# A change to a kernel

A Trainium2 kernel in Tile. Each change is traced through the code before it is run; then its result is given, and at the end why.

## The inputs

From the reference program:

~~~python
D_MODEL = 1024
BATCH = 1
SEQ = 1024
DEPTH = 1
GRID_W = 64
CTX_LEN = 256
N_MIXERS = 2
CONV_WIDTH = 3
GLA_HEADS = 4
GLA_DK_TOT = D_MODEL // 2
GLA_DV_TOT = D_MODEL
GLA_DK = GLA_DK_TOT // GLA_HEADS
GLA_DV = GLA_DV_TOT // GLA_HEADS
GLA_GATE_RANK = 16
GLA_TAU = 16.0
GLA_CHUNK = 64
D_FF = -(-8 * D_MODEL // (3 * 256)) * 256
N_ADA = 6
EPS = 1e-6
kernel_name = "hybrid_conv_gla_diffusion_trunk"
_drawn_inputs = setup_inputs
def setup_inputs(seed: int = 0) -> dict:
    key = jax.random.key(seed)
    ks = jax.random.split(key, 24)
    n_conv = (DEPTH + N_MIXERS - 1) // N_MIXERS
    n_gla = DEPTH // N_MIXERS
    nrm = lambda k, shape, s: jax.random.normal(k, shape, jnp.float32) * s
    d = D_MODEL
    return {
        "x": nrm(ks[0], (BATCH, SEQ, d), 1.0),
        "c": nrm(ks[1], (BATCH, d), 1.0),
        "ctx": nrm(ks[2], (BATCH, CTX_LEN, d), 1.0),
        "c_ctx": nrm(ks[3], (d,), 1.0),
        "ada_w": nrm(ks[4], (DEPTH, d, N_ADA * d), 0.5 * d ** -0.5),
        "ada_b": nrm(ks[5], (DEPTH, N_ADA * d), 0.01),
        "norm1_g": 1.0 + nrm(ks[6], (DEPTH, d), 0.02),
        "norm2_g": 1.0 + nrm(ks[7], (DEPTH, d), 0.02),
        "conv_w_in": nrm(ks[8], (n_conv, d, 3 * d), d ** -0.5),
        "conv_w": nrm(ks[9], (n_conv, CONV_WIDTH, d), CONV_WIDTH ** -0.5),
        "conv_w_out": nrm(ks[10], (n_conv, d, d), d ** -0.5),
        "gla_w_in": nrm(ks[11], (n_gla, d, 2 * GLA_DK_TOT + 2 * GLA_DV_TOT), d ** -0.5),
        "gla_b_r": nrm(ks[12], (n_gla, GLA_DV_TOT), 0.01),
        "gla_w_a1": nrm(ks[13], (n_gla, 2, d, GLA_GATE_RANK), d ** -0.5),
        "gla_w_a2": nrm(ks[14], (n_gla, 2, GLA_GATE_RANK, GLA_DK_TOT), GLA_GATE_RANK ** -0.5),
        "gla_b_a": nrm(ks[15], (n_gla, 2, GLA_DK_TOT), 0.01),
        "gla_norm_g": 1.0 + nrm(ks[16], (n_gla, GLA_DV), 0.02),
        "gla_w_out": nrm(ks[17], (n_gla, GLA_DV_TOT, d), GLA_DV_TOT ** -0.5),
        "ffn_w_in": nrm(ks[18], (DEPTH, d, 2 * D_FF), d ** -0.5),
        "ffn_w_out": nrm(ks[19], (DEPTH, D_FF, d), D_FF ** -0.5),
        "final_g": 1.0 + nrm(ks[20], (d,), 0.02),
    }
def setup_inputs(seed=0):
    import zlib
    import numpy as np
    out = dict(_drawn_inputs(seed))
    spreads = {}
    factors = {'ada_b': 3.418, 'norm1_g': 4.455, 'norm2_g': 34.029, 'final_g': 8.688}
    for name, (base, spread) in spreads.items():
        noise = np.random.default_rng([zlib.crc32(name.encode()), seed]).standard_normal(out[name].shape)
        drawn = base * np.exp(spread * noise) if base else spread * noise
        out[name] = __import__('jax').numpy.asarray(drawn.astype(out[name].dtype))
    for name, factor in factors.items():
        out[name] = (out[name] * factor).astype(out[name].dtype)
    return out
~~~

## The kernel

This version passes the check below.

~~~python
import itertools
from contextlib import ExitStack, nullcontext
import concourse.bass as bass
import concourse.tile as tile
from concourse import mybir
from concourse.masks import make_identity
from concourse._compat import with_exitstack
F32 = mybir.dt.float32
F32R = mybir.dt.float32r
AF = mybir.ActivationFunctionType
ALU = mybir.AluOpType
ENG = mybir.EngineType
P = 128
H = 512
GRID_W = 64
EPS = 1e-6
TERMS = ((0, 0), (0, 1), (1, 0))
@with_exitstack
def trunk_kernel(ctx: ExitStack, tc: tile.TileContext, x, c, ada_w, ada_b, norm1_g, norm2_g,
                 conv_w_in, conv_w, conv_w_out, ffn_w_in, ffn_w_out, final_g, out):
    nc = tc.nc
    x, out = x[0], out[0]
    T, D = x.shape
    KD = D // P
    KH = KD // 2
    NT = T // P
    TH = H // P
    FF = ffn_w_out.shape[1]
    NF = FF // P
    FH = NF // 2
    ada_w = ada_w[0]
    conv_w_in, conv_w_out, conv_w = conv_w_in[0], conv_w_out[0], conv_w[0]
    ffn_w_in, ffn_w_out = ffn_w_in[0], ffn_w_out[0]
    cst = ctx.enter_context(tc.tile_pool(name="cst", bufs=1))
    sb = ctx.enter_context(tc.tile_pool(name="sb", bufs=1))
    dram = ctx.enter_context(tc.tile_pool(name="dram", bufs=1, space=bass.MemoryType.DRAM))
    psp = ctx.enter_context(tc.tile_pool(name="psp", bufs=8, space=bass.MemoryType.PSUM))
    def f(ap):
        return ap.bitcast(F32)
    def t_s(name, shape, dt=F32):
        return sb.tile(shape, dt, name=name, tag="s", bufs=32)
    def t_sr(name, shape):
        return t_s(name, shape, F32R)
    def t_wop(name, shape):
        return sb.tile(shape, F32R, name=name, tag="wop", bufs=8)
    def t_wraw(name, shape):
        return sb.tile(shape, F32, name=name, tag="wraw", bufs=5)
    def t4(name, shape=None):
        return sb.tile(shape or [P, D], F32, name=name, tag="t4", bufs=3)
    def t2(name, shape=None):
        return sb.tile(shape or [P, H], F32, name=name, tag="t2", bufs=6)
    def tiny(name):
        return sb.tile([P, 1], F32, name=name, tag="tiny", bufs=8)
    def bank(name):
        return psp.tile([P, H], F32, name=name, tag="ps")
    def sub(o, a, b):
        return nc.vector.tensor_tensor(o, a, b, op=ALU.subtract)
    def add(o, a, b):
        return nc.vector.tensor_tensor(o, a, b, op=ALU.add)
    def mul(o, a, b):
        return nc.vector.tensor_tensor(o, a, b, op=ALU.mult)
    def split(hi, lo, raw):
        nc.scalar.copy(hi, raw)
        sub(lo, raw, f(hi))
    def in_order(*engines):
        return tc.manual_schedule(engines=set(engines))
    ident = cst.tile([P, P], F32, name="ident")
    ones = cst.tile([P, 1], F32, name="ones")
    mhalf = cst.tile([P, 1], F32, name="mhalf")
    def rows_of(name, vectors):
        rows = t2(name)[:, :P]
        nc.vector.memset(rows, 0.0)
        for r, queue, v in vectors:
            v = v.rearrange("o (k p) -> (o k) p", p=P)
            queue.dma_start(rows[r:r + v.shape[0], :], v)
        return rows
    def columns_of(name, n, rows):
        ps = bank(f"{name}_ps")
        nc.tensor.transpose(ps[:, :P], rows, ident)
        cols = cst.tile([P, n], F32, name=name)
        nc.vector.tensor_copy(cols, ps[:, :n])
        return cols
    R_C, R_G1, R_AB, R_G2, R_CW = 0, KD, 2 * KD, 0, KD
    rows1 = rows_of("rows1", ((R_C, nc.scalar, c), (R_AB, nc.scalar, ada_b), (R_G1, nc.gpsimd, norm1_g)))
    make_identity(nc, ident)
    nc.gpsimd.memset(ones, 1.0)
    nc.gpsimd.memset(mhalf, -0.5)
    rows2 = rows_of("rows2", ((R_G2, nc.gpsimd, norm2_g), (R_CW, nc.gpsimd, conv_w)))
    nc.scalar.activation(rows1[:KD, :], rows1[:KD, :], AF.Silu)
    cols = columns_of("cols", 8 * KD, rows1)
    cs, g1c, ab = cols[:, R_C:R_C + KD], cols[:, R_G1:R_G1 + KD], cols[:, R_AB:]
    ab1 = cst.tile([P, 6 * KD], F32, name="ab1")
    nc.vector.tensor_scalar(ab1, ab, 1.0, None, op0=ALU.add)
    aw = ada_w.rearrange("(k p) (j d) -> p k j d", p=P, j=6)
    class Ada:
        def __init__(self, j0, nj, d0, w, tiles, direct=0, accs=1):
            self.j0, self.d0, self.w = j0, d0, w
            self.name = f"ada{j0}_{d0}"
            self.acc = [t2(f"{self.name}_acc{i}", [P, nj, w]) for i in range(accs)]
            kk = D // (nj * w)
            self.rows = []
            for k0 in range(0, KD, kk):
                raw = next(tiles)(f"{self.name}_w{k0}", [P, kk, nj, w])
                for j in range(nj):
                    self.last_load = nc.sync.dma_start(raw[:, :, j, :], aw[:, k0:k0 + kk, j0 + j, d0:d0 + w]).ins
                self.rows += [raw[:, i] for i in range(kk)]
            self.done, self.upto = 0, KD - direct
        def sums(self, n=KD):
            for k in range(self.done, min(self.done + n, self.upto)):
                acc, by = self.acc[k % len(self.acc)], cs[:, k:k + 1]
                if k < len(self.acc):
                    nc.vector.tensor_scalar(acc, self.rows[k], by, None, op0=ALU.mult)
                else:
                    nc.vector.scalar_tensor_tensor(acc, self.rows[k], by, acc, op0=ALU.mult, op1=ALU.add)
                self.done = k + 1
        def total(self):
            self.ps = []
            for i in range(self.w // P):
                ps = bank(f"{self.name}_ps{i}")
                for j in range(2):
                    parts = [(self.rows[k], cs[:, k:k + 1]) for k in range(self.upto, KD)] + [(acc, ones) for acc in self.acc]
                    for n, (rows, by) in enumerate(parts):
                        nc.tensor.matmul(ps[:, j:j + 1], lhsT=rows[:, j, i * P:(i + 1) * P], rhs=by,
                                         start=n == 0, stop=n == len(parts) - 1)
                self.ps.append(ps)
        def columns(self, g, scale, shift):
            for i, ps in enumerate(self.ps):
                k, j0 = self.d0 // P + i, self.j0
                nc.vector.tensor_scalar(scale[:, k:k + 1], ps[:, 1:2], ab1[:, (j0 + 1) * KD + k:(j0 + 1) * KD + k + 1],
                                        g[:, k:k + 1], op0=ALU.add, op1=ALU.mult)
                nc.vector.tensor_scalar(shift[:, k:k + 1], ps[:, 0:1], ab[:, j0 * KD + k:j0 * KD + k + 1], None, op0=ALU.add)
        def row(self, to):
            ps = bank(f"{self.name}_ps")
            nc.tensor.matmul(ps[0:1, :], lhsT=ones, rhs=self.acc[0][:, 0, :], start=True, stop=True)
            b = t2(f"{self.name}_b")
            nc.gpsimd.dma_start(b[0:1, :], ada_b[0:1, self.j0 * D + self.d0:self.j0 * D + self.d0 + self.w])
            add(b[0:1, :], ps[0:1, :], b[0:1, :])
            nc.gpsimd.dma_start(to[:, self.d0:self.d0 + self.w], b[0:1, :])
    scale1, shift1, scale2, shift2 = [cst.tile([P, KD], F32, name=n) for n in ("scale1", "shift1", "scale2", "shift2")]
    def rstd_of(sums, name):
        ms = tiny(f"{name}_ms")
        nc.gpsimd.tensor_scalar(ms, sums, 1.0 / D, EPS, op0=ALU.mult, op1=ALU.add)
        r = tiny(f"{name}_r")
        nc.gpsimd.tensor_tensor(r, ms, mhalf, op=ALU.pow)
        return r
    QUARTER = {(0, 0): "11", (0, 1): "12", (1, 0): "21", (1, 1): "22"}
    A = {}
    def a_tiles(name, kp):
        A[name, kp] = [t_sr(f"A{name}{s}{kp}", [P, 2, H]) for s in "hl"]
        return A[name, kp]
    def operand(name, kp, raw):
        split(*a_tiles(name, kp), raw)
    xT = [[t_s(f"xT{h}_{kp}", [P, 2, H]) for kp in range(KH)] for h in range(2)]
    class Tokens:
        def __init__(self, t):
            self.t, self.h, self.i, self.ps = t, t // TH, t % TH, {}
            self.x = t_s(f"x{t}", [P, D])
            nc.sync.dma_start(self.x, x[t * P:(t + 1) * P, :])
        def squares(self):
            self.ss = tiny(f"x{self.t}_ss")
            nc.scalar.activation(xT[1][self.i].rearrange("p k t -> p (k t)"), self.x, AF.Square, accum_out=self.ss)
        def rstd(self):
            self.r = rstd_of(self.ss, f"x{self.t}")
        def scale(self):
            if self.h == 0:
                nc.vector.tensor_scalar(self.x, self.x, self.r, None, op0=ALU.mult)
            else:
                nc.scalar.mul(self.x, self.x, self.r)
        def transposes(self, g):
            self.ps[g] = bank(f"xT{self.t}_{g}")
            for i in range(4):
                k = 4 * g + i
                nc.tensor.transpose(self.ps[g][:, i * P:(i + 1) * P], self.x[:, k * P:(k + 1) * P], ident)
        def copies(self, g, vector=(False, False)):
            for kp, vector in zip((2 * g, 2 * g + 1), vector):
                o = xT[self.h][kp][:, :, self.i * P:(self.i + 1) * P]
                src = self.ps[g][:, (kp % 2) * 2 * P:(kp % 2 + 1) * 2 * P].rearrange("p (k t) -> p k t", k=2)
                if vector:
                    nc.vector.tensor_copy(o, src)
                else:
                    nc.scalar.copy(o, src)
    def h_of(k, h):
        hi, lo = A[QUARTER[h, k // KH], k % KH // 2]
        return hi[:, k % 2, :], lo[:, k % 2, :]
    def modulate1(k, h):
        o = xT[h][k // 2][:, k % 2, :]
        nc.scalar.activation(o, o, AF.Identity, scale=scale1[:, k:k + 1], bias=shift1[:, k:k + 1])
        nc.scalar.copy(h_of(k, h)[0], o)
    def low1(k, h):
        hi, lo = h_of(k, h)
        sub(lo, xT[h][k // 2][:, k % 2, :], f(hi))
    C0 = 2
    JS = (2, 1, 0)
    for h in range(1):
        for kp in range(2):
            a_tiles("11", kp), a_tiles("12", kp)
    w0, w0raw, ps0 = [None] * KD, [None] * KD, {}
    def load0(k):
        w0raw[k] = t_wraw(f"w0r_{k}", [P, 3, C0 * P])
        nc.sync.dma_start(w0raw[k], conv_w_in[k * P:(k + 1) * P, :].rearrange("p (j n) -> p j n", j=3)[:, :, :C0 * P])
    def high0(k):
        w0[k] = [(t_sr if k % 2 else t_wop)(f"w0{s}_{k}", [P, 3, C0 * P]) for s in "hl"]
        nc.scalar.copy(w0[k][0], w0raw[k])
    def low0(k):
        sub(w0[k][1], w0raw[k], f(w0[k][0]))
    def term0(k, h, cts=range(C0)):
        for ct in cts:
            for j in JS:
                if k == 0:
                    ps0[ct, j, h] = bank(f"u{ct}_{j}_{h}")
                for i, (wi, hi) in enumerate(TERMS):
                    mm = nc.tensor.matmul(ps0[ct, j, h], lhsT=w0[k][wi][:, j, ct * P:(ct + 1) * P], rhs=h_of(k, h)[hi],
                                          start=(k == 0 and i == 0), stop=(k == KD - 1 and i == 2))
        return mm.ins
    vd = dram.tile([KD, P, T], F32, name="vd")
    def convolve(ct, u, cv):
        cw = [cwc[:, t * KD + ct:t * KD + ct + 1] for t in range(3)]
        nc.scalar.mul(cv, u, cw[1])
        u3 = u.rearrange("p (r w) -> p r w", w=GRID_W)
        cv3 = cv.rearrange("p (r w) -> p r w", w=GRID_W)
        nc.vector.scalar_tensor_tensor(cv3[:, :, 1:], u3[:, :, :-1], cw[0], cv3[:, :, 1:], op0=ALU.mult, op1=ALU.add)
        nc.vector.scalar_tensor_tensor(cv3[:, :, :-1], u3[:, :, 1:], cw[2], cv3[:, :, :-1], op0=ALU.mult, op1=ALU.add)
    def mixed0(ct, h):
        u, cv = [t2(f"{n}{ct}_{h}") for n in ("u", "cv")]
        nc.scalar.copy(u, ps0[ct, 2, h])
        mul(u, ps0[ct, 1, h], u)
        convolve(ct, u, cv)
        mul(cv, ps0[ct, 0, h], cv)
        nc.gpsimd.dma_start(vd[ct, :, h * H:(h + 1) * H], cv)
    class Pair:
        PLAN = {"P1": ("X", "11"), "P6": ("X", "S2"), "P7": ("X", "S3"), "P4": ("X", "22"), "P2": ("Y", "12"),
                "P5": ("Z", "S1"), "P3": ("Z", "S4")}
        def __init__(self, name, columns, tile=t_wop):
            self.name, self.w, self.banks, self.raw = name, {}, {}, []
            for j, src in enumerate(columns):
                raw = t_wraw(f"wr_{name}_{j}", [P, KD, P])
                self.last_load = nc.sync.dma_start(raw, src.rearrange("(k p) n -> p k n", p=P)).ins
                self.raw.append(raw)
            self.weight("P1", self.raw[0][:, :KH, :], tile)
            self.weight("P2", self.raw[0][:, KH:, :], tile)
        def weight(self, pname, raw, tile=t_wop):
            w = self.w[pname] = tile(f"B{pname}_{self.name}", [P, 2, KH, P])
            split(w[:, 0], w[:, 1], raw)
        def weights(self, tile=t_wop):
            (b11, b21), (b12, b22) = [(raw[:, :KH, :], raw[:, KH:, :]) for raw in self.raw]
            sub(b11, b12, b11)
            self.weight("P5", b11, tile)
            self.weight("P3", b22)
            sub(b12, b22, b12)
            sub(b22, b22, b11)
            self.weight("P6", b22, tile)
            self.weight("P7", b12, tile)
            sub(b21, b21, b22)
            self.weight("P4", b21, tile)
        def products(self, *names):
            for name in names:
                into, aname = self.PLAN[name]
                first = into not in self.banks
                if first:
                    self.banks[into] = bank(f"{into}_{self.name}")
                ps, w = self.banks[into], self.w[name]
                for kp in range(2):
                    for kk in range(2):
                        for i, (wi, hi) in enumerate(TERMS):
                            mm = nc.tensor.matmul(ps, lhsT=w[:, wi, 2 * kp + kk, :], rhs=A[aname, kp][hi][:, kk, :],
                                                  start=(first and kp == 0 and kk == 0 and i == 0),
                                                  stop=(kp == 1 and kk == 1 and i == 2),
                                                  skip_group_check=not first)
                self.last_mm = mm.ins
                self.after(name, ps)
        def after(self, name, ps):
            if name == "P1":
                self.e = t4(f"e_{self.name}")
                self.p1, self.u2 = self.e[:, :H], self.e[:, H:]
                nc.scalar.copy(self.p1, ps)
            elif name == "P6":
                nc.scalar.copy(self.u2, ps)
            elif name == "P7":
                self.u3 = t2(f"u3_{self.name}")
                nc.scalar.copy(self.u3, ps)
                self.c22(self.banks["Z"], self.u3)
            elif name == "P2":
                self.c11(ps, self.p1)
            elif name == "P4":
                self.c21(ps)
            elif name == "P3":
                self.c12(ps, self.u2)
                self.finish()
        def finish(self):
            pass
    def in_turn(pairs, between=None):
        prev = None
        for p in itertools.chain(pairs, [None]):
            started = p is not None and "X" in p.banks
            if p is not None:
                if started and "P6" not in p.w:
                    p.weights()
                p.products("P6" if started else "P1")
            if prev is not None:
                prev.products("P4", "P3")
                if between:
                    between(prev)
            if p is not None:
                if "P6" not in p.w:
                    p.weights()
                if "Y" not in p.banks:
                    p.products("P2")
                if not started:
                    p.products("P6")
                p.products("P5", "P7")
            prev = p
    class Mix(Pair):
        def __init__(self, ct, j, prev):
            self.ct, self.j, self.prev = ct, j, prev
            self.o = prev.o if prev else {}
            super().__init__(f"m{ct}_{j}", [conv_w_in[:, j * D + (ct + i) * P:j * D + (ct + i + 1) * P] for i in range(2)],
                             t_sr if ct == C0 and j > 0 else t_wop)
        def to(self, i, h):
            if self.j == 2 and i not in self.o:
                self.o[i] = t_s(f"u{self.ct + i}", [P, 2, H])
            return self.o[i][:, h, :]
        def c11(self, ps, p1):
            if self.j == 2:
                add(self.to(0, 0), ps, p1)
            else:
                add(p1, ps, p1)
                mul(self.to(0, 0), self.to(0, 0), p1)
        def c21(self, ps):
            if self.j == 2:
                nc.scalar.copy(self.to(0, 1), ps)
            else:
                mul(self.to(0, 1), ps, self.to(0, 1))
        def c22(self, ps, u3):
            if self.j == 2:
                add(self.to(1, 1), ps, u3)
            else:
                add(u3, ps, u3)
                mul(self.to(1, 1), self.to(1, 1), u3)
        def c12(self, ps, u2):
            if self.j == 2:
                add(self.to(1, 0), ps, u2)
            else:
                add(u2, ps, u2)
                mul(self.to(1, 0), self.to(1, 0), u2)
        def finish(self):
            if self.j == 1:
                for i in range(2):
                    cv = t_s(f"cv{self.ct + i}", [P, 2, H])
                    convolve(self.ct + i, self.o[i].rearrange("p h t -> p (h t)"), cv.rearrange("p h t -> p (h t)"))
                    self.o[i] = cv
            elif self.j == 0:
                for i in range(2):
                    nc.gpsimd.dma_start(vd[self.ct + i].rearrange("p (h t) -> p h t", h=2), self.o[i])
    def operands(raw):
        s1 = [t_wraw(f"S1_{kp}", [P, 2, H]) for kp in range(2)]
        for kp in range(2):
            add(s1[kp], raw[1][kp], raw[1][kp + 2])
            operand("S1", kp, s1[kp])
        yield
        for kp in range(2):
            sub(raw[1][kp], raw[0][kp], raw[1][kp])
            sub(raw[0][kp], s1[kp], raw[0][kp])
            operand("S2", kp, raw[0][kp])
        yield
        for kp in range(2):
            operand("S3", kp, raw[1][kp])
        yield
        for kp in range(2):
            sub(raw[0][kp + 2], raw[0][kp + 2], raw[0][kp])
            operand("S4", kp, raw[0][kp + 2])
        yield
    def mixes():
        for ct in range(C0, KD, 2):
            p = None
            for j in JS:
                p = Mix(ct, j, p)
                yield p
    with in_order(ENG.SP, ENG.DVE, ENG.Activation, ENG.PE):
        xs = [Tokens(t) for t in range(TH)]
        pieces = []
        for k, n, direct, tiles in ((0, 1, 2, (t_s, t_s)), (1, 1, 0, (t_s, t_s)), (2, 1, 1, (t4, t4)), (3, 1, 1, (t4, t_wraw)),
                                    (4, 2, 1, (t_s,) * 4), (6, 2, 1, (t4, t4, t4, t_wraw))):
            pieces.append((k, n, direct, iter(tiles)))
        started = {}
        def start(i):
            k, n, direct, tiles = pieces[i]
            p = Ada(0, 2, k * P, n * P, tiles, direct, 2)
            p.ks = range(k, k + n)
            for kk in p.ks:
                load0(kk)
                started[kk] = p
        def columns(k):
            started[k].total()
            started[k].columns(g1c, scale1, shift1)
        start(0), start(1)
        p = started[0]
        for i in range(TH):
            xs[i].squares()
            xs[i].rstd()
        for i in range(TH):
            if i == TH - 1:
                p.sums(3)
            xs[i].scale()
            for g in range(2):
                xs[i].transposes(g)
                if i < TH - 1:
                    xs[i].copies(g)
        p.sums()
        high0(0)
        for g in range(2):
            xs[-1].copies(g, (g == 1, True))
        columns(0)
        modulate1(0, 0)
        high0(1)
        low0(0)
        started[1].sums(2)
        low1(0, 0)
        started[1].sums()
        nxt = 2
        mix = mixes()
        for k in range(KD):
            if nxt < len(pieces):
                start(nxt)
                nxt += 1
            if k == 1:
                cols2 = columns_of("cols2", 4 * KD, rows2)
                g2c, cwc = cols2[:, R_G2:R_G2 + KD], cols2[:, R_CW:]
            if k + 1 == KD:
                term0(k, 0)
                break
            q = started[k + 1]
            r = started.get(q.ks[-1] + 1)
            n = KD // len(q.ks)
            term0(k, 0, (0,))
            if r:
                r.sums(n // 2)
            if k + 1 == q.ks[0]:
                columns(k + 1)
            term0(k, 0, (1,))
            modulate1(k + 1, 0)
            if k + 2 < KD:
                high0(k + 2)
            low0(k + 1)
            if r:
                r.sums(n // 4)
            low1(k + 1, 0)
            if r:
                r.sums(n // 4)
            if k == 5:
                xs = [Tokens(TH + i) for i in range(TH)]
                for i in range(TH):
                    xs[i].squares()
                    xs[i].rstd()
            if k == 6:
                for i in range(TH):
                    xs[i].scale()
                two = [next(mix) for _ in range(2)]
        mixed0(0, 0)
        for m in two:
            m.products("P1")
        mixed0(1, 0)
        for i in range(TH):
            for g in range(2):
                xs[i].transposes(g)
                xs[i].copies(g, (False, g == 1))
        for m in two:
            m.products("P2")
    for kp in range(2):
        a_tiles("21", kp), a_tiles("22", kp)
    for k in range(KD):
        modulate1(k, 1)
        low1(k, 1)
        term0(k, 1)
    ops = operands(xT)
    next(ops)
    for ct in range(C0):
        mixed0(ct, 1)
    for _ in ops:
        pass
    g_rows = [dram.tile([1, D], F32, name=f"g{n}_row") for n in (1, 2)]
    pieces = [(2, 1, 0, H), (2, 1, H, H)] + [(3, 2, d0, 2 * P) for d0 in range(0, D, 2 * P)]
    pending = []
    small = itertools.cycle([t_wraw])
    def finish_piece(p=None):
        a = pending.pop(0)
        with tc.issue_after(p.last_mm) if p else nullcontext():
            if a.j0 == 3:
                a.total()
                a.columns(g2c, scale2, shift2)
            else:
                a.row(g_rows[a.j0 == 5])
    def start_piece(p):
        with tc.issue_after(p.last_load):
            a = Ada(*pieces.pop(0), small)
        a.sums()
        pending.append(a)
    def between_mixes(p):
        if pending and p.j == 2:
            finish_piece(p)
        if pending and p.j == 0:
            finish_piece(p)
        if pieces and p.j != 1:
            start_piece(p)
    in_turn(itertools.chain(two, mix), between_mixes)
    wo = []
    for k in range(KD):
        raw = t_wraw(f"wor_{k}", [P, D])
        nc.sync.dma_start(raw, conv_w_out[k * P:(k + 1) * P, :])
        wo.append([t_sr(f"wo{s}_{k}", [P, D]) for s in "hl"])
        split(*wo[k], raw)
    g1 = t_wraw("g1", [P, D])
    nc.gpsimd.dma_start(g1, g_rows[0].broadcast_to([P, D]))
    x1d = dram.tile([T, D], F32, name="x1d")
    h2 = [[None] * KH, [None] * KH]
    def h2_of(t, xn):
        h, ts = t // TH, slice((t % TH) * P, (t % TH + 1) * P)
        for g in range(2):
            ps2 = bank(f"x1T{t}_{g}")
            for i in range(4):
                k = 4 * g + i
                nc.tensor.transpose(ps2[:, i * P:(i + 1) * P], xn[:, k * P:(k + 1) * P], ident)
            for i in range(4):
                k = 4 * g + i
                if t % TH == 0 and k % 2 == 0:
                    h2[h][k // 2] = t_s(f"h2_{k}_{h}", [P, 2, H])
                o, src = h2[h][k // 2][:, k % 2, ts], ps2[:, i * P:(i + 1) * P]
                if i % 2:
                    nc.scalar.activation(o, src, AF.Identity, scale=scale2[:, k:k + 1], bias=shift2[:, k:k + 1])
                else:
                    nc.vector.tensor_scalar(o, src, scale2[:, k:k + 1], shift2[:, k:k + 1], op0=ALU.mult, op1=ALU.add)
    def v_tile(t, parts):
        hi, lo = [t_wop(f"v{s}_t{t}", [P, KD, P]) for s in "hl"]
        for a, b in parts:
            nc.sync.dma_start(f(lo[:, a:b, :]), vd[a:b, :, t * P:(t + 1) * P].rearrange("k p t -> p k t"))
            split(hi[:, a:b, :], lo[:, a:b, :], f(lo[:, a:b, :]))
        return hi, lo
    ys, vt, xr = {}, {}, {}
    def y_steps(t, ks, at=None, then=None):
        if t not in ys:
            ys[t] = [bank(f"y{t}_{n}") for n in range(2)]
        for k in ks:
            for n in range(2):
                for i, (vi, wi) in enumerate(TERMS):
                    mm = nc.tensor.matmul(ys[t][n], lhsT=vt[t][vi][:, k, :], rhs=wo[k][wi][:, n * H:(n + 1) * H],
                                          start=(k == 0 and i == 0), stop=(k == KD - 1 and i == 2))
            if k == at:
                with tc.issue_after(mm.ins):
                    then()
    def residual(t):
        xt = t4(f"xr{t}")
        nc.sync.dma_start(xt, x[t * P:(t + 1) * P, :])
        x1 = t4(f"x1_{t}")
        last = t == NT - 1
        ss = [tiny(f"x1_{t}_ss{n}") for n in range(1 + last)]
        for n in range(2):
            ns = slice(n * H, (n + 1) * H)
            mul(x1[:, ns], ys[t][n], g1[:, ns])
            add(x1[:, ns], x1[:, ns], xt[:, ns])
            if last:
                nc.scalar.activation(xt[:, ns], x1[:, ns], AF.Square, accum_out=ss[n])
        if last:
            add(ss[0], ss[0], ss[1])
        else:
            nc.scalar.activation(xt, x1, AF.Square, accum_out=ss[0])
        nc.gpsimd.dma_start(x1d[t * P:(t + 1) * P, :], x1)
        r = rstd_of(ss[0], f"x1_{t}")
        nc.scalar.mul(xt, x1, r)
        xr[t] = xt
    K0 = KD - 2
    for t in range(2):
        vt[t] = v_tile(t, ((0, K0), (K0, KD)))
        y_steps(t, range(K0))
    while pending:
        finish_piece()
    for t in range(2):
        vt[t + 2] = v_tile(t + 2, ((0, KD),))
        y_steps(t, range(K0, KD))
        residual(t)
    for t in range(2, NT):
        if t + 2 < NT:
            vt[t + 2] = v_tile(t + 2, ((0, KD),))
        def then():
            for i in range(t - 1 if t > 2 else 0, t):
                h2_of(i, xr[i])
        y_steps(t, range(KD), 4, then)
        residual(t)
        if t == TH + 1:
            for kp in range(2):
                operand("11", kp, h2[0][kp])
    for kp in range(2):
        operand("12", kp, h2[0][kp + 2])
    class Gate(Pair):
        def __init__(self, ft):
            self.ft = ft
            super().__init__(f"f{ft}", [ffn_w_in[:, j * FF + ft * P:j * FF + (ft + 1) * P] for j in range(2)])
        def c11(self, ps, p1):
            self.sa = t2(f"sa_{self.ft}")
            add(self.sa, ps, p1)
            nc.scalar.activation(self.sa, self.sa, AF.Silu)
        def c21(self, ps):
            self.sc = t2(f"sc_{self.ft}")
            nc.scalar.activation(self.sc, ps, AF.Silu)
        def c22(self, ps, u3):
            add(u3, ps, u3)
        def c12(self, ps, u2):
            add(u2, ps, u2)
        def finish(self):
            at = self.at = t_s(f"a_{self.ft}", [P, 2, H])
            mul(at[:, 1, :], self.u3, self.sc)
            mul(at[:, 0, :], self.u2, self.sa)
    ad = {n: dram.tile([FH, P, H], F32, name=f"ad_{n}") for n in ("11", "12", "22", "S1", "S2", "S3", "S4")}
    acts = {}
    sums_left = []
    def spill(p):
        i = p.ft % FH
        acts[p.ft] = p.at
        if p.ft < FH:
            nc.gpsimd.dma_start(ad["11"][i], p.at[:, 0, :])
            return
        nc.gpsimd.dma_start(ad["12"][i], p.at[:, 0, :])
        nc.gpsimd.dma_start(ad["22"][i], p.at[:, 1, :])
        if i == FH - 1:
            sums_left.append(i)
        else:
            spill_sums(i)
    def spill_sums(i):
        a, at = acts.pop(i), acts.pop(i + FH)
        sx, sy = t_s(f"asx_{i}", [P, 2, H]), t_s(f"asy_{i}", [P, 2, H])
        add(sx[:, 0, :], a[:, 1, :], at[:, 1, :])
        sub(sx[:, 1, :], sx[:, 0, :], a[:, 0, :])
        sub(sy[:, 0, :], a[:, 0, :], a[:, 1, :])
        sub(sy[:, 1, :], at[:, 0, :], sx[:, 1, :])
        nc.gpsimd.dma_start(ad["S1"][i], sx[:, 0, :])
        nc.gpsimd.dma_start(ad["S2"][i], sx[:, 1, :])
        nc.gpsimd.dma_start(ad["S3"][i], sy[:, 0, :])
        nc.gpsimd.dma_start(ad["S4"][i], sy[:, 1, :])
    order = [ft for i in range(FH) for ft in (i, i + FH)]
    two = [Gate(ft) for ft in order[:2]]
    for p in two:
        p.weights(t_sr)
    three = two + [Gate(order[2])]
    for p in two:
        p.products("P1")
    h2_of(NT - 1, xr[NT - 1])
    three[2].products("P1")
    for p in three:
        p.products("P2")
    ops = operands(h2)
    next(ops)
    for p in two:
        p.products("P5")
    next(ops)
    for p in two:
        p.products("P6")
    next(ops)
    for p in two:
        p.products("P7")
    for kp in range(2):
        operand("22", kp, h2[1][kp + 2])
    for p in two:
        p.products("P4")
    next(ops)
    for p in two:
        p.products("P3")
        spill(p)
    pieces += [(5, 1, 0, H), (5, 1, H, H)]
    def between_gates(p):
        spill(p)
        if pending:
            finish_piece(p)
        elif pieces:
            start_piece(p)
    in_turn(itertools.chain(three[2:], map(Gate, order[3:])), between_gates)
    queued = []
    def load(o, src):
        with tc.issue_after(queued[-1]) if queued else nullcontext():
            queued.append(nc.sync.dma_start(o, src).ins)
    ksteps = [(k, min(2, FH - k)) for k in range(0, FH, 2)]
    wq = {"11": (0, 0), "12": (0, 1), "21": (1, 0), "22": (1, 1)}
    tchain = {}
    def wsource(pname, k, n):
        def part(name, where=t_wraw):
            o = where(f"w3_{pname}_{name}_{k}", [P, 2, H])
            kh, nh = wq[name]
            r0 = (kh * FH + k) * P
            load(o[:, :n], ffn_w_out[r0:r0 + n * P, nh * H:(nh + 1) * H].rearrange("(k p) n -> p k n", p=P))
            return o[:, :n]
        if pname == "P1":
            return part("11")
        if pname == "P2":
            o = part("21")
            sub(tchain[k], o, tchain[k])
            return o
        if pname == "P3":
            return part("22")
        if pname == "P5":
            tchain[k] = part("12", t_s)
            sub(tchain[k], tchain[k], part("11"))
        elif pname == "P6":
            sub(tchain[k], part("22"), tchain[k])
        elif pname == "P7":
            o = part("22")
            sub(o, o, part("12"))
            return o
        return tchain[k]
    top, bot = [None] * TH, [None] * TH
    L, R = slice(0, H), slice(H, D)
    def x1_part(t, name, cols, tile):
        x1 = tile(f"{name}{t}", [P, cols.stop - cols.start])
        load(x1, x1d[t * P:(t + 1) * P, cols])
        return x1
    def residual_part(t, z, to, x1, cols):
        mul(to, z, g2[:, cols])
        add(to, to, x1)
        i = 2 * t + (cols is R)
        nc.scalar.activation(x1, to, AF.Square, accum_out=parts[:, i:i + 1])
    parts = cst.tile([P, 2 * NT], F32, name="parts")
    x1b = [None] * TH
    def top_left(t):
        zl = top[t][:, L]
        residual_part(t, zl, zl, x1_part(t, "x1l", L, t2), L)
        mul(zl, zl, fg[:, L])
    def rstd_sum(t):
        s = tiny(f"z{t}_ss")
        add(s, parts[:, 2 * t:2 * t + 1], parts[:, 2 * t + 1:2 * t + 2])
        return rstd_of(s, f"z{t}")
    def epilogue(pname, t, z):
        if pname == "P1":
            top[t] = t_s(f"top{t}", [P, D])
            nc.scalar.copy(top[t][:, L], z)
        elif pname == "P5":
            bot[t] = t_s(f"bot{t}", [P, D])
            nc.scalar.copy(bot[t][:, R], z)
        elif pname == "P6":
            nc.scalar.copy(top[t][:, R], z)
        elif pname == "P2":
            add(top[t][:, L], z, top[t][:, L])
            add(top[t][:, R], top[t][:, R], bot[t][:, R])
            if t < 2:
                top_left(t)
        elif pname == "P7":
            nc.scalar.copy(bot[t][:, L], z)
            x1 = x1b[t] = x1_part(t + TH, "x1", slice(0, D), t_s)
            zr = bot[t][:, R]
            add(zr, bot[t][:, L], zr)
            residual_part(t + TH, zr, zr, x1[:, R], R)
            mul(zr, zr, fg[:, R])
            if t >= 2:
                top_left(t)
        elif pname == "P3":
            zr = top[t][:, R]
            add(zr, z, zr)
            residual_part(t, zr, zr, x1_part(t, "x1r", R, t2), R)
            r = rstd_sum(t)
            nc.vector.scalar_tensor_tensor(zr, zr, r, fg[:, R], op0=ALU.mult, op1=ALU.mult)
            nc.scalar.mul(top[t][:, L], top[t][:, L], r)
            nc.gpsimd.dma_start(out[t * P:(t + 1) * P, :], top[t])
        else:
            zl, rows = bot[t][:, L], out[(t + TH) * P:(t + TH + 1) * P]
            residual_part(t + TH, z, zl, x1b[t][:, L], L)
            r = rstd_sum(t + TH)
            nc.vector.scalar_tensor_tensor(zl, zl, r, fg[:, L], op0=ALU.mult, op1=ALU.mult)
            nc.scalar.mul(bot[t][:, R], bot[t][:, R], r)
            nc.sync.dma_start(rows[:, L], zl)
            nc.scalar.dma_start(rows[:, R], bot[t][:, R])
    zx = [None] * TH
    done = None
    for pname, aname in (("P1", "11"), ("P5", "S1"), ("P6", "S2"), ("P2", "12"), ("P7", "S3"), ("P3", "S4"), ("P4", "22")):
        into_x = pname in ("P1", "P6", "P7", "P4")
        fresh = pname == "P1" or not into_x
        zs = zx if into_x else [None] * TH
        if fresh:
            zs[:] = [bank(f"z{pname}_{t}") for t in range(TH)]
        ops = []
        final = pname == "P4"
        def weights3(k, n):
            wr = wsource(pname, k, n)
            wt = t_sr if final and k >= 8 else t_wop
            w = [wt(f"w3{s}_{pname}_{k}", [P, 2, H])[:, :n] for s in "hl"]
            nc.scalar.copy(w[0], wr)
            return w, wr
        def tokens3(k, n):
            hi, lo = [t_sr(f"a3{s}_{pname}_{k}", [P, 2, H])[:, :n] for s in "hl"]
            load(f(lo), ad[aname][k:k + n].rearrange("k p t -> p k t"))
            nc.scalar.copy(hi, f(lo))
            return (hi, lo), f(lo)
        def low3(k):
            for (hi, lo), raw in ops[k // 2]:
                sub(lo, raw, f(hi))
        def steps(t, k):
            (a, _), (w, _) = ops[k // 2]
            for i, (ai, wi) in enumerate(TERMS):
                mm = nc.tensor.matmul(zs[t], lhsT=a[ai][:, k % 2, t * P:(t + 1) * P], rhs=w[wi][:, k % 2, :],
                                      start=(fresh and k == 0 and i == 0), stop=(k == FH - 1 and i == 2),
                                      skip_group_check=not fresh)
            return mm.ins
        early = {k: weights3(k, n) for k, n in ksteps[:2]} if pname == "P1" else {}
        group = TH - 1 if final else TH
        for k, n in ksteps:
            ops.append((tokens3(k, n), early.get(k) or weights3(k, n)))
            if k >= 2:
                low3(k - 2)
                while sums_left:
                    spill_sums(sums_left.pop())
                for kk in range(k - 2, k):
                    for t in range(group):
                        steps(t, kk)
                if done and k // 2 - 1 < TH:
                    epilogue(done[0], k // 2 - 1, done[1][k // 2 - 1])
            if pname == "P6" and k == 4:
                g2, fg = t_s("g2", [P, D]), t_s("fg", [P, D])
                load(g2, g_rows[1].broadcast_to([P, D]))
                load(fg, final_g.rearrange("(o d) -> o d", o=1).broadcast_to([P, D]))
        low3(FH - 1)
        for t in range(group):
            mm = steps(t, FH - 1)
        if final:
            for t in range(group):
                epilogue(pname, t, zs[t])
            with tc.issue_after(mm):
                for k in range(FH):
                    steps(TH - 1, k)
            epilogue(pname, TH - 1, zs[TH - 1])
        done = (pname, zs)
_INS = ["x", "c", "ada_w", "ada_b", "norm1_g", "norm2_g", "conv_w_in", "conv_w", "conv_w_out",
        "ffn_w_in", "ffn_w_out", "final_g"]
_OUTS = [((1, 1024, 1024), "float32")]
def kernel(**inputs):
    import numpy as _np
    import concourse.bacc as _bacc
    import concourse.tile as _tile
    from concourse import mybir as _mybir
    from concourse.bass_utils import run_bass_kernel_spmd as _run
    nc = _bacc.Bacc("TRN2", target_bir_lowering=False, num_devices=1)
    arrays, args = {}, []
    for name in _INS:
        a = _np.ascontiguousarray(inputs[name])
        arrays[f"in_{name}_dram"] = a
        args.append(nc.dram_tensor(f"in_{name}_dram", a.shape, _mybir.dt.from_np(a.dtype), kind="ExternalInput").ap())
    for i, (shape, dtype) in enumerate(_OUTS):
        dt = _mybir.dt.from_np(_np.dtype(dtype))
        args.append(nc.dram_tensor(f"out_{i}_dram", shape, dt, kind="ExternalOutput").ap())
    with _tile.TileContext(nc) as tc:
        trunk_kernel(tc, *args)
    r = _run(nc, [arrays], core_ids=[0])
    got = tuple(r.results[0][f"out_{i}_dram"] for i in range(len(_OUTS)))
    return got[0]
~~~

## The check

Each version is built for the chip and then run in the instruction-level simulator with its race detector on. The run must end, and the outputs must be finite and agree with the reference within bounds. A version can fail by a data race, a semaphore race, a deadlock, NaN or inf, wrong values, a read of memory that it has not written, or a refusal by the build. The simulator fills memory that was never written with NaN and refuses most reads of bytes that still belong to an earlier tile. Tile gives a tile its slot at its first write; tiles of one tag take their slots in the order in which the code first writes them, while other ready work may be reordered; a deadlock over slots is found when the kernel is built.

## Change 1, to the kernel above

~~~diff
--- before.py
+++ after.py
@@ -93,7 +93,7 @@
     nc.vector.tensor_scalar(ab1, ab, 1.0, None, op0=ALU.add)
     aw = ada_w.rearrange("(k p) (j d) -> p k j d", p=P, j=6)
     class Ada:
-        def __init__(self, j0, nj, d0, w, tiles, direct=0, accs=1):
+        def __init__(self, j0, nj, d0, w, tiles, accs=1):
             self.j0, self.d0, self.w = j0, d0, w
             self.name = f"ada{j0}_{d0}"
             self.acc = [t2(f"{self.name}_acc{i}", [P, nj, w]) for i in range(accs)]
@@ -104,9 +104,9 @@
                 for j in range(nj):
                     self.last_load = nc.sync.dma_start(raw[:, :, j, :], aw[:, k0:k0 + kk, j0 + j, d0:d0 + w]).ins
                 self.rows += [raw[:, i] for i in range(kk)]
-            self.done, self.upto = 0, KD - direct
+            self.done = 0
         def sums(self, n=KD):
-            for k in range(self.done, min(self.done + n, self.upto)):
+            for k in range(self.done, min(self.done + n, KD)):
                 acc, by = self.acc[k % len(self.acc)], cs[:, k:k + 1]
                 if k < len(self.acc):
                     nc.vector.tensor_scalar(acc, self.rows[k], by, None, op0=ALU.mult)
@@ -118,17 +118,15 @@
             for i in range(self.w // P):
                 ps = bank(f"{self.name}_ps{i}")
                 for j in range(2):
-                    parts = [(self.rows[k], cs[:, k:k + 1]) for k in range(self.upto, KD)] + [(acc, ones) for acc in self.acc]
-                    for n, (rows, by) in enumerate(parts):
-                        nc.tensor.matmul(ps[:, j:j + 1], lhsT=rows[:, j, i * P:(i + 1) * P], rhs=by,
-                                         start=n == 0, stop=n == len(parts) - 1)
+                    for n, acc in enumerate(self.acc):
+                        nc.tensor.matmul(ps[:, j:j + 1], lhsT=acc[:, j, i * P:(i + 1) * P], rhs=ones,
+                                         start=n == 0, stop=n == len(self.acc) - 1)
                 self.ps.append(ps)
-        def columns(self, g, scale, shift):
-            for i, ps in enumerate(self.ps):
-                k, j0 = self.d0 // P + i, self.j0
-                nc.vector.tensor_scalar(scale[:, k:k + 1], ps[:, 1:2], ab1[:, (j0 + 1) * KD + k:(j0 + 1) * KD + k + 1],
-                                        g[:, k:k + 1], op0=ALU.add, op1=ALU.mult)
-                nc.vector.tensor_scalar(shift[:, k:k + 1], ps[:, 0:1], ab[:, j0 * KD + k:j0 * KD + k + 1], None, op0=ALU.add)
+        def columns(self, i, g, scale, shift):
+            ps, k, j0 = self.ps[i], self.d0 // P + i, self.j0
+            nc.vector.tensor_scalar(scale[:, k:k + 1], ps[:, 1:2], ab1[:, (j0 + 1) * KD + k:(j0 + 1) * KD + k + 1],
+                                    g[:, k:k + 1], op0=ALU.add, op1=ALU.mult)
+            nc.vector.tensor_scalar(shift[:, k:k + 1], ps[:, 0:1], ab[:, j0 * KD + k:j0 * KD + k + 1], None, op0=ALU.add)
         def row(self, to):
             ps = bank(f"{self.name}_ps")
             nc.tensor.matmul(ps[0:1, :], lhsT=ones, rhs=self.acc[0][:, 0, :], start=True, stop=True)
@@ -162,7 +160,7 @@
         def rstd(self):
             self.r = rstd_of(self.ss, f"x{self.t}")
         def scale(self):
-            if self.h == 0:
+            if self.h == 0 or self.i > 1:
                 nc.vector.tensor_scalar(self.x, self.x, self.r, None, op0=ALU.mult)
             else:
                 nc.scalar.mul(self.x, self.x, self.r)
@@ -220,11 +218,14 @@
         cv3 = cv.rearrange("p (r w) -> p r w", w=GRID_W)
         nc.vector.scalar_tensor_tensor(cv3[:, :, 1:], u3[:, :, :-1], cw[0], cv3[:, :, 1:], op0=ALU.mult, op1=ALU.add)
         nc.vector.scalar_tensor_tensor(cv3[:, :, :-1], u3[:, :, 1:], cw[2], cv3[:, :, :-1], op0=ALU.mult, op1=ALU.add)
-    def mixed0(ct, h):
-        u, cv = [t2(f"{n}{ct}_{h}") for n in ("u", "cv")]
+    first = {}
+    def gated0(ct, h):
+        u = first[ct, h] = t2(f"u{ct}_{h}")
         nc.scalar.copy(u, ps0[ct, 2, h])
         mul(u, ps0[ct, 1, h], u)
-        convolve(ct, u, cv)
+    def mixed0(ct, h):
+        cv = t2(f"cv{ct}_{h}")
+        convolve(ct, first[ct, h], cv)
         mul(cv, ps0[ct, 0, h], cv)
         nc.gpsimd.dma_start(vd[ct, :, h * H:(h + 1) * H], cv)
     class Pair:
@@ -377,23 +378,24 @@
                 yield p
     with in_order(ENG.SP, ENG.DVE, ENG.Activation, ENG.PE):
         xs = [Tokens(t) for t in range(TH)]
-        pieces = []
-        for k, n, direct, tiles in ((0, 1, 2, (t_s, t_s)), (1, 1, 0, (t_s, t_s)), (2, 1, 1, (t4, t4)), (3, 1, 1, (t4, t_wraw)),
-                                    (4, 2, 1, (t_s,) * 4), (6, 2, 1, (t4, t4, t4, t_wraw))):
-            pieces.append((k, n, direct, iter(tiles)))
-        started = {}
-        def start(i):
-            k, n, direct, tiles = pieces[i]
-            p = Ada(0, 2, k * P, n * P, tiles, direct, 2)
+        spans = [(0, 1, (t_s, t_s)), (1, 1, (t_s, t_s)), (2, 2, (t4, t4, t4, t_wraw)), (4, 2, (t_s,) * 4),
+                 (6, 2, (t4, t4, t4, t_wraw))]
+        def piece():
+            k, n, tiles = spans.pop(0)
+            p = Ada(0, 2, k * P, n * P, iter(tiles), 2)
             p.ks = range(k, k + n)
             for kk in p.ks:
                 load0(kk)
-                started[kk] = p
-        def columns(k):
-            started[k].total()
-            started[k].columns(g1c, scale1, shift1)
-        start(0), start(1)
-        p = started[0]
+            return p
+        def columns(p):
+            if KD - 1 in p.ks:
+                high0(KD - 1)
+            for i, k in enumerate(p.ks):
+                p.columns(i, g1c, scale1, shift1)
+                modulate1(k, 0)
+                if KD - 1 not in p.ks:
+                    high0(k + 1)
+        p, r = piece(), piece()
         for i in range(TH):
             xs[i].squares()
             xs[i].rstd()
@@ -408,61 +410,50 @@
         p.sums()
         high0(0)
         for g in range(2):
-            xs[-1].copies(g, (g == 1, True))
-        columns(0)
-        modulate1(0, 0)
-        high0(1)
+            xs[-1].copies(g)
         low0(0)
-        started[1].sums(2)
-        low1(0, 0)
-        started[1].sums()
-        nxt = 2
-        mix = mixes()
-        for k in range(KD):
-            if nxt < len(pieces):
-                start(nxt)
-                nxt += 1
-            if k == 1:
-                cols2 = columns_of("cols2", 4 * KD, rows2)
-                g2c, cwc = cols2[:, R_G2:R_G2 + KD], cols2[:, R_CW:]
-            if k + 1 == KD:
+        p.total()
+        columns(p)
+        while r:
+            then = piece() if spans else None
+            n = KD // len(p.ks)
+            for k in p.ks:
+                r.sums(n)
+                low1(k, 0)
+                low0(k + 1)
+                if k == p.ks[-1]:
+                    r.total()
                 term0(k, 0)
-                break
-            q = started[k + 1]
-            r = started.get(q.ks[-1] + 1)
-            n = KD // len(q.ks)
-            term0(k, 0, (0,))
-            if r:
-                r.sums(n // 2)
-            if k + 1 == q.ks[0]:
-                columns(k + 1)
-            term0(k, 0, (1,))
-            modulate1(k + 1, 0)
-            if k + 2 < KD:
-                high0(k + 2)
-            low0(k + 1)
-            if r:
-                r.sums(n // 4)
-            low1(k + 1, 0)
-            if r:
-                r.sums(n // 4)
-            if k == 5:
+            if not then:
                 xs = [Tokens(TH + i) for i in range(TH)]
                 for i in range(TH):
                     xs[i].squares()
                     xs[i].rstd()
-            if k == 6:
-                for i in range(TH):
-                    xs[i].scale()
-                two = [next(mix) for _ in range(2)]
-        mixed0(0, 0)
-        for m in two:
-            m.products("P1")
-        mixed0(1, 0)
+            columns(r)
+            p, r = r, then
         for i in range(TH):
+            xs[i].scale()
+        low0(KD - 1)
+        low1(KD - 2, 0)
+        low1(KD - 1, 0)
+        mix = mixes()
+        def transposed(i):
             for g in range(2):
                 xs[i].transposes(g)
-                xs[i].copies(g, (False, g == 1))
+                xs[i].copies(g, (False, True))
+        cols2 = columns_of("cols2", 4 * KD, rows2)
+        g2c, cwc = cols2[:, R_G2:R_G2 + KD], cols2[:, R_CW:]
+        term0(KD - 2, 0)
+        transposed(0), transposed(1)
+        two = [next(mix) for _ in range(2)]
+        term0(KD - 1, 0)
+        gated0(0, 0)
+        transposed(2), transposed(3)
+        mixed0(0, 0)
+        two[0].products("P1")
+        gated0(1, 0)
+        two[1].products("P1")
+        mixed0(1, 0)
         for m in two:
             m.products("P2")
     for kp in range(2):
@@ -474,6 +465,7 @@
     ops = operands(xT)
     next(ops)
     for ct in range(C0):
+        gated0(ct, 1)
         mixed0(ct, 1)
     for _ in ops:
         pass
@@ -486,7 +478,8 @@
         with tc.issue_after(p.last_mm) if p else nullcontext():
             if a.j0 == 3:
                 a.total()
-                a.columns(g2c, scale2, shift2)
+                for i in range(len(a.ps)):
+                    a.columns(i, g2c, scale2, shift2)
             else:
                 a.row(g_rows[a.j0 == 5])
     def start_piece(p):
~~~

### Trace

1. Hunks in order.
 - `Ada`: `direct` and `self.upto` go. `sums` runs to `KD`, `total` multiplies only accumulators by `ones`, and `columns` takes an index `i`. Touches tags `t2` and `ps`.
 - `Tokens.scale`: second-half tokens 2 and 3 move to DVE.
 - `mixed0` splits into `gated0` (writes `u`, kept in `first`) and `mixed0` (`cv`).
 - The in-order block: five spans instead of six, with new `piece`, `columns(p)` and a `while r` loop. `cols2`, the scales, transposes, mixes and P1/P2 are reordered. Touches tags `s`, `wop`, `wraw`, `t4`, `t2` and `ps`.
 - Second half: `gated0(ct, 1)` goes before `mixed0(ct, 1)`.
 - `finish_piece` loops over `a.ps`.

2. Arguments. `Ada(0, 2, k * P, n * P, iter(tiles), 2)` binds `accs=2`. The later `Ada(*pieces.pop(0), small)` has four values plus tiles, so `accs=1`. For n=1, w=128 and kk=1024/256=4, giving two tiles. For n=2, w=256 and kk=2, giving four tiles. Tile lists are 2, 2, 4, 4, 4 long, so no iterator runs dry. Accumulators are [128,2,256] at most, 2 KiB, the `t2` size.

3. Are all eight rows summed before each `total`? Piece 0 gets `sums(3)` and then `sums()`. Trip 1 (p={0}, r={1}): n=8, one call. Trip 2 (p={1}, r={2,3}): 8. Trip 3 (p={2,3}, r={4,5}): 4+4. Trip 4 (p={4,5}, r={6,7}): 4+4. `r.total()` comes at the last k, after that call. Complete. Nothing reads the deleted `upto` any more.

4. PSUM flags in `total`: column 0 gets start and then an accumulating matmul (two accumulators), then column 1 starts in the same bank. Does the second start spoil column 0? The Trainium skill's PSUM page says a first matmul clears written bits, not data. Column 0's group has already ended, so its value stands. With one accumulator, start and stop coincide.

5. Weights of step k. `high0`: 0 explicitly; 1 in `columns({0})`; 2 in `columns({1})`; 3 and 4 in `columns({2,3})`; 5 and 6 in `columns({4,5})`; 7 at the head of `columns({6,7})`. `low0`: 0 before the loop; 1; 2; 3,4; 5,6 in trips 1 to 4; 7 after the loop. Each `low0(k)` follows `high0(k)` and precedes `term0(k)`: for example `low0(4)` runs at k=3, and `term0(4, 0)` in trip 4. No index is missed or doubled. `load0` is issued by the `piece()` of the same or an earlier trip: `high0(4)` in trip 2 follows `load0(4)` in trip 2, and `high0(6)` in trip 3 follows `load0(6)` in trip 3.

6. Tokens operand. `p.columns(i, ...)` writes scale and shift k before `modulate1(k, 0)` reads them. `low1(k)` follows: k=0 to 5 in the loop, 6 and 7 after it, before `term0(6, 0)` and `term0(7, 0)`. P1 reads A11 (k 0 to 3) and P2 reads A12 (k 4 to 7), both filled by then.

7. PSUM slots, eight. Trip 1: one bank for `total` and six for `term0(0)`, 7. Trip 2: 6+2=8, the earlier single bank having been read by `columns(r)`. Trips 3 and 4: two again, the previous pair read by the DVE lines of the preceding `columns`. Could PE stall on a reader that comes later in DVE order? Each `columns(r)` ends its trip before the next `total`, so no. After the loop: 6 plus `cols2_ps`, then transposes, 8 at most in use; each reuse waits on copies placed earlier on DVE or ACT. `gated0(0, 0)` frees two, `mixed0(0, 0)` a third, before the X bank of P1. At the end of the block two X banks remain; six for half 1 make 8.

8. `wraw`, five slots, in write order: w0r0, w0r1, ada2_w6, w0r2, w0r3 (full); w0r4 after `low0(0)`; w0r5 after `low0(1)`, both already behind trip 2. Trip 3: w0r2 and ada2_w6 are free, so ada6_w6 and w0r6 fit. w0r7 must wait for `low0(3)`, which lies later in the program. Does this close a ring? `low0(3)` sits behind `r.sums(4)` on piece {4,5}, whose loads SP issued in trip 2, and behind `high0(3)` from trip 2. None needs w0r7, so SP is released. The four mix loads come after `low0(7)`.

9. `t4`, three slots: piece {2,3} takes three, summed in trip 2; piece {6,7} reloads them in trip 3. The `e` tiles of P1 come after those sums. `wop`: w0 of k=0,2,4,6 makes exactly 8; the P1 and P2 weights of the two mixes are both `t_sr` (ct=2, j=2 and 1), so they need none.

10. `s`, 32 slots, the tightest count. xT 8, A11/A12 8, w0 odd up to 8, second tokens 4: 28. Piece {4,5} holds 4 until trip 3's sums. The second tokens load in trip 4, after that release: 16+6+4=26, then w0_7 gives 28. The mixes add P1 and P2 weights for two mixes, 4, making 32 exactly, while tokens are still held by `transposed(2)` and `transposed(3)`. The next `s` tile is u2 in `c11`, after all transposes free four. Fits without a later dependency. In half 1, each new A pair follows release of w0_1, w0_3, w0_5.

11. `t2`, six slots. rows2 now lives until `cols2` after the loop. With two pieces' accumulators that is 1+4=5. Afterwards u and cv add at most four, with rows2 released. A `tiny` peak is four r plus passing ss and ms, within 8.

12. Is `cwc` bound before use? `cols2` is made before any `mixed0`; `gated0` does not read it. `first[ct, h]` is set by `gated0` before each `mixed0`: (0,0), (1,0), (0,1), (1,1).

13. `squares` of second tokens scribbles on `xT[1][i]`. All four squares precede every `copies` into `xT[1]`, and the four transposed copies rewrite each tile whole: i=0..3 by g=0,1 covers all columns. No scratch value survives.

14. `scale` on DVE with pointer scalar `self.r` is the same form as half 0's. Dropping the direct matmuls changes fp32 summation order; values stay within rounding.

15. Weighing: no fault was met. The riskiest place is the exactly full `s` tag when both mixes split their weights. It is closed by piece {4,5}'s last `r.sums(n)` in trip 3, ahead of the second tokens' loads. The forecast is a pass, with the remaining doubt on slot order in the in-order block.

Verdict before the run: it passes the check (chance of passing: 89 in 100).

### Result

The version passed the check.

## Why change 1 passed

A near version deadlocked:

~~~text
DeadlockException: Deadlock detected!
Tile cols2_ps_370 (needed by I-371, InstMatmult from kernel.py::79) is waiting for a slot of tag 'ps' of pool 'psp' (bufs=8); all of that tag's slots are held by ada0_256_ps0_342, ada0_256_ps1_347, u0_0_0_291, u0_1_0_287, u0_2_0_283, u1_0_0_303, u1_1_0_299, u1_2_0_295.
Tile w0r_7_404 (needed by I-405, InstDMACopy from kernel.py::199) is waiting for a slot of tag 'wraw' of pool 'sb' (bufs=5); all of that tag's slots are held by ada0_768_w6_399, w0r_3_266, w0r_4_328, w0r_5_330, w0r_6_402.
If the tiles on a line above must be live at the same time, raise bufs= for their tag or give some of them another tag.
[cut]
~~~

From that version to this one (the hunks that bear on the fault; 6 others are left out):

~~~diff
--- before.py
+++ after.py
@@ -407,42 +411,48 @@
         high0(0)
         for g in range(2):
-            xs[-1].copies(g, (g == 1, True))
+            xs[-1].copies(g)
         low0(0)
         p.total()
         columns(p)
-        mix = mixes()
-        while p:
+        while r:
             then = piece() if spans else None
+            n = KD // len(p.ks)
             for k in p.ks:
-                if r:
-                    r.sums(KD // len(p.ks))
+                r.sums(n)
                 low1(k, 0)
-                if k + 1 < KD:
-                    low0(k + 1)
-                if k == p.ks[-1] and r:
+                low0(k + 1)
+                if k == p.ks[-1]:
                     r.total()
                 term0(k, 0)
-                if k == 1:
-                    cols2 = columns_of("cols2", 4 * KD, rows2)
-                    g2c, cwc = cols2[:, R_G2:R_G2 + KD], cols2[:, R_CW:]
-            if r:
-                columns(r)
-            if not then and r:
+            if not then:
                 xs = [Tokens(TH + i) for i in range(TH)]
                 for i in range(TH):
                     xs[i].squares()
                     xs[i].rstd()
-                for i in range(TH):
-                    xs[i].scale()
-                two = [next(mix) for _ in range(2)]
+            columns(r)
             p, r = r, then
-        mixed0(0, 0)
-        for m in two:
-            m.products("P1")
-        mixed0(1, 0)
         for i in range(TH):
+            xs[i].scale()
+        low0(KD - 1)
+        low1(KD - 2, 0)
+        low1(KD - 1, 0)
+        mix = mixes()
+        def transposed(i):
             for g in range(2):
                 xs[i].transposes(g)
-                xs[i].copies(g, (False, g == 1))
+                xs[i].copies(g, (False, True))
+        cols2 = columns_of("cols2", 4 * KD, rows2)
+        g2c, cwc = cols2[:, R_G2:R_G2 + KD], cols2[:, R_CW:]
+        term0(KD - 2, 0)
+        transposed(0), transposed(1)
+        two = [next(mix) for _ in range(2)]
+        term0(KD - 1, 0)
+        gated0(0, 0)
+        transposed(2), transposed(3)
+        mixed0(0, 0)
+        two[0].products("P1")
+        gated0(1, 0)
+        two[1].products("P1")
+        mixed0(1, 0)
         for m in two:
             m.products("P2")
~~~

The resource that decides is PSUM: tag `ps` has eight slots. `term0` opens six banks on its first trip and keeps them until `gated0` and `mixed0`. From the second trip, `r.total()` takes two more, making eight, and only `columns(r)` reads those two.

In the near version `if k == 1: cols2 = columns_of(...)` came after `r.total()` and before `columns(r)`. Its bank was a ninth. The message lists the holders: `ada0_256_ps0_342`, `ada0_256_ps1_347` and six `u` tiles, with `cols2_ps_370` waiting. Inside `in_order`, the transpose and its DVE copy stand ahead of the readers that would free a bank, which closes the ring. The `w0r_7_404` line is likely a consequence: `w0r_3_266` is freed by `low0(3)`, behind that stuck copy on DVE.

This version makes `cols2` after the loop. The last `columns(r)` has then read the two banks of piece {6,7}, so `cols2_ps` is the seventh. Each `total()` in the loop likewise comes after the `columns(r)` that ends the previous trip. The rule, a full tag whose only releases lie behind the waiter in a fixed order, comes from the code and the message.

On a chip. No chip run of this version is shown, and a pass in the simulator leaves that open.

The trace in hindsight. Step 7 decided it: six plus two banks, each pair read before the next `total`, and `cols2_ps` after the loop. Step 10, "making 32 exactly", is false: the mixes' splits follow `transposed(0)` and `transposed(1)` on ACT, so two token tiles are already free. The count is 8+8+8+2+4 = 30. Step 10, "each new A pair follows release", is false for the first of the four pairs: it needs none, since even with the four mix weights counted as held 29+2 = 31; the other three follow w0_1, w0_3 and w0_5. Step 15, "exactly full `s` tag", repeats the wrong 32 and ranks it above PSUM, which does reach its limit of eight. The pass settles the doubt on slot order.

To carry over. When a temporary PSUM tile is moved within a block of fixed engine order, count the banks open at that point and check that a release needed by it does not stand later on the engines that it blocks.
